# A change to a kernel

A Trainium2 kernel in Tile for eight cores. Each change is traced through the code before it is run; then its result is given, and at the end why.

## The inputs

From the reference program:

~~~python
D_MODEL = 1024
BATCH = 1
SEQ = 2048
DEPTH = 1
DEC_BATCH = 1
DEC_SEQ = 2048
PAST_LEN = 128
HEAD_DIM = 64
A_HEADS = 8
A_KV_HEADS = 2
A_GROUP = A_HEADS // A_KV_HEADS
B_HEADS = 8
A_WIDTH = A_HEADS * HEAD_DIM
A_KV_WIDTH = A_KV_HEADS * HEAD_DIM
B_WIDTH = B_HEADS * HEAD_DIM
MIX_WIDTH = A_WIDTH + B_WIDTH
WINDOW = 128
A_BLOCK = 128
ROT_DIM = HEAD_DIM // 4
ROPE_THETA = 500000.0
GRID_W = 64
NA_ROWS_MAX = 8
NA_COLS = 16
NA_COL_BLOCK = 16
NA_KEY_COLS = 32
NA_N_COL_BLOCKS = GRID_W // NA_COL_BLOCK
PLE_DIM = 256
EPS = 1e-6
IN_WIDTHS = (A_WIDTH, A_KV_WIDTH, A_KV_WIDTH, A_WIDTH, B_WIDTH, B_WIDTH, B_WIDTH, B_WIDTH)
IN_WIDTH = sum(IN_WIDTHS)
IN_SPLITS = [int(v) for v in np.cumsum(IN_WIDTHS)[:-1]]
kernel_name = 'hymba_style_window_gqa_neighbourhood_encoder'
_drawn_inputs = setup_float32
def setup_float32(seed: int = 0) -> dict:
    key = jax.random.key(0)
    ks = jax.random.split(key, 16)
    f32 = jnp.float32
    nrm = jax.random.normal
    return {
        'x_prompt': nrm(ks[0], (BATCH, SEQ, D_MODEL), f32),
        'x_sample': nrm(ks[1], (DEC_BATCH, DEC_SEQ, D_MODEL), f32),
        'p_prompt': nrm(ks[2], (DEPTH, BATCH, SEQ, PLE_DIM), f32),
        'p_sample': nrm(ks[3], (DEPTH, DEC_BATCH, DEC_SEQ, PLE_DIM), f32),
        'norm_w': 1.0 + 0.02 * nrm(ks[4], (DEPTH, D_MODEL), f32),
        'w_in': nrm(ks[5], (DEPTH, D_MODEL, IN_WIDTH), f32) * D_MODEL ** -0.5,
        'q_norm_a': 1.0 + 0.02 * nrm(ks[6], (DEPTH, HEAD_DIM), f32),
        'k_norm_a': 1.0 + 0.02 * nrm(ks[7], (DEPTH, HEAD_DIM), f32),
        'sink_a': 0.5 * nrm(ks[8], (DEPTH, A_HEADS), f32),
        'q_norm_b': 1.0 + 0.02 * nrm(ks[9], (DEPTH, HEAD_DIM), f32),
        'k_norm_b': 1.0 + 0.02 * nrm(ks[10], (DEPTH, HEAD_DIM), f32),
        'rpb_b': 0.1 * nrm(ks[11], (DEPTH, B_HEADS, 2 * NA_ROWS_MAX - 1, 2 * NA_COLS - 1), f32),
        'w_out': nrm(ks[12], (DEPTH, MIX_WIDTH, D_MODEL), f32) * MIX_WIDTH ** -0.5,
        'w_ple': nrm(ks[13], (DEPTH, PLE_DIM, D_MODEL), f32) * PLE_DIM ** -0.5,
        'w_ple_gate': nrm(ks[14], (DEPTH, D_MODEL, D_MODEL), f32) * D_MODEL ** -0.5,
    }
def setup_float32(seed=0):
    import zlib
    import numpy as np
    out = dict(_drawn_inputs(seed))
    spreads = {}
    factors = {'norm_w': 8.0,
     'q_norm_a': 8.0,
     'k_norm_a': 8.0,
     'sink_a': 8.0,
     'q_norm_b': 8.0,
     'k_norm_b': 8.0,
     'rpb_b': 8.0,
     'p_prompt': 3.543,
     'p_sample': 3.551,
     'w_ple': 3.537,
     'w_ple_gate': 5.069}
    for name, (base, spread) in spreads.items():
        noise = np.random.default_rng([zlib.crc32(name.encode()), seed]).standard_normal(out[name].shape)
        drawn = base * np.exp(spread * noise) if base else spread * noise
        out[name] = jnp.asarray(drawn.astype(out[name].dtype))
    for name, factor in factors.items():
        out[name] = (out[name] * factor).astype(out[name].dtype)
    return out
def setup_inputs():
    return {k: jnp.asarray(v).astype(jnp.bfloat16) for k, v in setup_float32(0).items()}
~~~

## The kernel

This version passes the check below.

~~~python
import numpy as np
import ml_dtypes
from contextlib import ExitStack
import concourse.bass as bass
import concourse.tile as tile
from concourse import mybir
from concourse.libnrt import (
    PhysicalAddress,
    get_dma_mask_from_physical,
    logical_to_physical_core_id,
)
BF = mybir.dt.bfloat16
F32 = mybir.dt.float32
HF = mybir.dt.float16
ACT = mybir.ActivationFunctionType
ALU = mybir.AluOpType
AX = mybir.AxisListType
NEG = -1e30
EPS = 1e-6
COLS = (384, 512, 512, 384)
VAR = (0, 1, 1, 2)
ROWS = (4, 8, 0, 12)
def input_shard_spec():
    return {}
def _tables():
    bf = ml_dtypes.bfloat16
    ident = np.eye(128, dtype=np.float32).astype(bf)
    inv = np.power(500000.0, -np.arange(0, 16, 2, dtype=np.float64) / 16.0)
    rope = np.zeros((8, 128, 4, 2, 16), np.float32)
    amask = np.full((8, 128, 3, 384), NEG, np.float32)
    bm = [np.full((8, 128, w), NEG, np.float32) for w in (384, 512, 384)]
    p = np.arange(128)
    for core in range(8):
        c = core % 4
        for j in range(4):
            pos = 512 * c + j * 128 + p
            ang = pos[:, None] * inv[None, :]
            rope[core, :, j, 0, :8] = np.cos(ang)
            rope[core, :, j, 0, 8:] = np.cos(ang)
            rope[core, :, j, 1, :8] = -np.sin(ang)
            rope[core, :, j, 1, 8:] = np.sin(ang)
        for v, j in enumerate((0, 1, 3)):
            q = 512 * c + 128 * j + p[:, None]
            k = 512 * c + 128 * (j - 1) + np.arange(384)[None, :]
            ok = (np.abs(k - q) <= 128) & (k >= 0) & (k < 2048)
            amask[core, :, v][ok] = 0.0
        rr, cc = p // 16, p % 16
        row = 8 * c + rr
        rs = np.clip(row - 4, 0, 24)[:, None]
        for v, n in enumerate((0, 1, 3)):
            ri, ci = [], []
            for s in (n, n + 1):
                c0, w = (0, 8) if s == 0 else ((56, 8) if s == 4 else (16 * s - 8, 16))
                for d in range(4):
                    ri.append(np.repeat(ROWS[d] + np.arange(4), w))
                    ci.append(np.tile(c0 + np.arange(w), 4))
            kr = (8 * c - 4 + np.concatenate(ri))[None, :]
            kc = np.concatenate(ci)[None, :]
            cs = np.clip(16 * n + cc - 8, 0, 48)[:, None]
            ok = (kr >= rs) & (kr < rs + 8) & (kc >= cs) & (kc < cs + 16)
            bm[v][core][ok] = 0.0
    bmask = np.concatenate(bm, axis=2)
    return (
        ident,
        rope.reshape(8 * 128, -1),
        amask.reshape(8 * 128, -1).astype(bf),
        bmask.reshape(8 * 128, -1).astype(bf),
    )
def kernel(tc, ins, outs):
    nc = tc.nc
    V, S, G, T, Y = nc.vector, nc.scalar, nc.gpsimd, nc.tensor, nc.sync
    pid = nc.partition_id()
    ident_np, rope_np, amask_np, bmask_np = _tables()
    ident_d = nc.inline_tensor(ident_np, name="c_ident")
    rope_d = nc.inline_tensor(rope_np, name="c_rope")
    amask_d = nc.inline_tensor(amask_np, name="c_amask")
    bmask_d = nc.inline_tensor(bmask_np, name="c_bmask")
    xs = (ins["x_prompt"][0], ins["x_sample"][0])
    ps = (ins["p_prompt"][0, 0], ins["p_sample"][0, 0])
    w_in = ins["w_in"][0]
    stag = nc.dram_tensor("stag", [2, 2048, 1024], BF)[:, :, :]
    rp = nc.dram_tensor("rp", [1, 136 + 3720 + 136], BF)[:, :]
    ud = nc.dram_tensor("ud", [16, 128, 32], BF)[:, :, :]
    with ExitStack() as es:
        pool = lambda name, bufs: es.enter_context(tc.sbuf_pool(name=name, bufs=bufs))
        psum = lambda name, bufs: es.enter_context(tc.psum_pool(name=name, bufs=bufs))
        cst = pool("cst", 1)
        big = pool("big", 1)
        xp = pool("xp", 2)
        sm = pool("sm", 4)
        wk = pool("wk", 2)
        fp = pool("fp", 4)
        sp = pool("sp", 3)
        pp = pool("pp", 3)
        pp2 = pool("pp2", 2)
        spp = psum("spp", 3)
        mmp = psum("mmp", 2)
        ptp = psum("ptp", 2)
        opp = psum("opp", 1)
        cidx = pid % 4
        def by_seq(emit):
            with tc.If(pid < 4) as cmp:
                emit(0)
            with cmp.Else():
                emit(1)
        def hand(name, dims):
            return bass.AP(tensor=ins[name], offset=0, ap=dims)
        warm = sm.tile([128, 1], F32, name="ss")
        V.memset(warm[:], 0.0)
        S.activation(out=warm[:], in_=warm[:], func=ACT.Exp)
        p_res = big.tile([128, 4, 256], BF, name="p_res")
        xn = big.tile([128, 4, 1024], BF, name="xg")
        def load_x(s):
            for j0, j1 in ((0, 1), (1, 2), (2, 4)):
                Y.dma_start(
                    out=xn[:, j0:j1, :],
                    in_=xs[s][bass.ds(cidx * 512 + 128 * j0, 128 * (j1 - j0)), :].rearrange("(j p) d -> p j d", p=128),
                )
        by_seq(load_x)
        ident = cst.tile([128, 128], BF, name="ident")
        S.dma_start(out=ident[:], in_=ident_d[:, :])
        identh = cst.tile([128, 128], HF, name="identh")
        V.tensor_copy(out=identh[:], in_=ident[:])
        nwb = cst.tile([128, 1024], BF, name="nwb")
        S.dma_start(out=nwb[:], in_=hand("norm_w", [[0, 128], [1, 1024]]))
        def wload(name, c0, n, eng, tag=None):
            tl = big.tile([128, 8, n], BF, name=tag or name)
            src = w_in.rearrange("(k p) n -> p k n", p=128)
            for h in range(2):
                eng.dma_start(out=tl[:, 4 * h : 4 * h + 4, :], in_=src[:, 4 * h : 4 * h + 4, c0 : c0 + n])
            return tl
        w_kva = wload("w_kva", 512, 256, Y)
        rope_t = cst.tile([128, 4, 2, 16], F32, name="rope_t")
        S.dma_start(out=rope_t[:].rearrange("p a b c -> p (a b c)"), in_=rope_d[bass.ds(pid * 128, 128), :])
        def bcast(name, n):
            tl = cst.tile([128, n], BF, name=name + "_b")
            G.dma_start(out=tl[:], in_=hand(name, [[0, 128], [1, n]]))
            return tl
        qnw = bcast("q_norm_a", 64)
        knw = bcast("k_norm_a", 64)
        sinkb = bcast("sink_a", 8)
        bw = cst.tile([128, 2], BF, name="bw")
        for i, nm in enumerate(("q_norm_b", "k_norm_b")):
            for h in range(2):
                G.dma_start(out=bw[64 * h : 64 * h + 64, i : i + 1], in_=hand(nm, [[1, 64], [1, 1]]))
        rpt = cst.tile([128, 136], BF, name="rpt")
        V.memset(rpt[:], 0.0)
        Y.dma_start(out=rp[:, 0:136], in_=rpt[0:1, :])
        Y.dma_start(out=rp[:, 3856:3992], in_=rpt[0:1, :])
        Y.dma_start(out=rp[:, 136:3856], in_=hand("rpb_b", [[0, 1], [1, 3720]]))
        w_qa = wload("w_qa", 0, 512, Y)
        Y.dma_start(
            out=ud.rearrange("c g u -> g c u"),
            in_=bass.AP(tensor=rp.tensor, offset=136 - 4 * 31 + 7, ap=[[31, 128], [-1, 16], [1, 32]]),
        )
        amask = cst.tile([128, 3, 384], BF, name="amask")
        Y.dma_start(out=amask[:].rearrange("p a b -> p (a b)"), in_=amask_d[bass.ds(pid * 128, 128), :])
        w_ga = wload("w_ga", 768, 512, Y)
        w_kvb = wload("w_kvb", 1792, 1024, Y, "w1024")
        R = big.tile([128, 8, 512], BF, name="ro")
        for rr in range(8):
            Y.dma_start(out=R[16 * rr : 16 * rr + 16, :, :], in_=bass.AP(tensor=ud.tensor, offset=32 * (7 - rr), ap=[[4096, 16], [480, 8], [1, 512]]))
        bmask = cst.tile([128, 1280], BF, name="bmask")
        Y.dma_start(out=bmask[:], in_=bmask_d[bass.ds(pid * 128, 128), :])
        w_qgb = big.tile([128, 8, 1024], BF, name="w1024b")
        wsrc = w_in.rearrange("(k p) n -> p k n", p=128)
        Y.dma_start(out=w_qgb[:, :, 0:512], in_=wsrc[:, :, 1280:1792])
        Y.dma_start(out=w_qgb[:, :, 512:1024], in_=wsrc[:, :, 2816:3328])
        wl = {}
        wl["w_ple"] = big.tile([128, 2, 1024], BF, name="w_ple")
        Y.dma_start(out=wl["w_ple"][:], in_=ins["w_ple"][0].rearrange("(k p) n -> p k n", p=128))
        wqk = cst.tile([128, 1], F32, name="wqk")
        V.tensor_tensor(out=wqk[:], in0=bw[:, 0:1], in1=bw[:, 1:2], op=ALU.mult)
        V.tensor_scalar(out=wqk[:], in0=wqk[:], scalar1=0.125, scalar2=None, op0=ALU.mult)
        sink = cst.tile([128, 8], F32, name="sink")
        nsink = cst.tile([128, 8], F32, name="nsink")
        V.tensor_copy(out=sink[:], in_=sinkb[:])
        V.tensor_scalar(out=nsink[:], in0=sinkb[:], scalar1=-1.0, scalar2=None, op0=ALU.mult)
        nhalf = cst.tile([128, 8], F32, name="nhalf")
        V.memset(nhalf[:], -0.5)
        wa = cst.tile([128, 2, 64], F32, name="wa")
        V.tensor_scalar(out=wa[:, 0, :], in0=qnw[:], scalar1=0.125, scalar2=None, op0=ALU.mult)
        V.tensor_copy(out=wa[:, 1, :], in_=knw[:])
        cw = cst.tile([128, 4, 2, 16], F32, name="cw")
        sw = cst.tile([128, 4, 2, 16], F32, name="sw")
        for i in range(2):
            wv = wa[:, i, 0:16].unsqueeze(1).to_broadcast([128, 4, 16])
            G.tensor_tensor(out=cw[:, :, i, :], in0=rope_t[:, :, 0, :], in1=wv, op=ALU.mult)
            for b in range(2):
                wv2 = wa[:, i, 8 - 8 * b : 16 - 8 * b].unsqueeze(1).to_broadcast([128, 4, 8])
                G.tensor_tensor(out=sw[:, :, i, 8 * b : 8 * b + 8], in0=rope_t[:, :, 1, 8 * b : 8 * b + 8], in1=wv2, op=ALU.mult)
        Tb = [cst.tile([128, 8, w], BF, name=f"T{v}") for v, w in enumerate((384, 512, 384))]
        def load_tok(dst, src):
            def emit(s):
                for rr in range(8):
                    Y.dma_start(
                        out=dst[16 * rr : 16 * rr + 16, :, :],
                        in_=src[s][bass.ds(cidx * 512 + 64 * rr, 64), :].rearrange("(n c) d -> c n d", c=16),
                    )
            by_seq(emit)
        def build_tables():
            R4 = R[:].rearrange("p h (i u) -> p h i u", u=32)
            for v, mo in ((0, 0), (1, 384), (2, 896)):
                off = 0
                for half in range(2):
                    w = 8 if (v, half) in ((0, 0), (2, 1)) else 16
                    u0 = 8 if (v, half) == (0, 0) else 16 * half
                    for d in range(4):
                        sl = slice(off, off + 4 * w)
                        V.tensor_tensor(
                            out=Tb[v][:, :, sl].rearrange("p h (r u) -> p h r u", u=w),
                            in0=R4[:, :, ROWS[d] : ROWS[d] + 4, u0 : u0 + w],
                            in1=bmask[:, mo + off : mo + off + 4 * w].rearrange("p (r u) -> p r u", u=w).unsqueeze(1).to_broadcast([128, 8, 4, w]),
                            op=ALU.add,
                        )
                        off += 4 * w
                        yield
        hTq = big.tile([128, 8, 512], HF, name="hTq")
        hTk = big.tile([128, 8, 512], HF, name="hTk")
        hTn = big.tile([128, 8, 512], HF, name="hx")
        kT = big.tile([128, 4, 4, 256], HF, name="kT")
        vo = big.tile([128, 3, 512], BF, name="vo")
        vh = big.tile([128, 3, 512], BF, name="vh")
        ve = big.tile([128, 2, 512], BF, name="ve")
        kva = big.tile([128, 6, 2, 128], HF, name="kva")
        qaT = big.tile([128, 4, 512], HF, name="qaT")
        qbT = big.tile([128, 4, 512], HF, name="qbT")
        def rstd(out, ssq, n, width):
            G.tensor_scalar(out=out, in0=ssq, scalar1=1.0 / n, scalar2=EPS, op0=ALU.mult, op1=ALU.add)
            G.tensor_tensor(out=out, in0=out, in1=nhalf[:, 0:width], op=ALU.pow)
        def norm_x(n):
            ss = sm.tile([128, 1], F32, name="ss")
            pj = xp.tile([128, 1024], BF, name="y")
            S.activation(out=pj[:], in_=xn[:, n, :], func=ACT.Square, accum_out=ss[:])
            rs = sm.tile([128, 1], F32, name="rs")
            rstd(rs[:], ss[:], 1024.0, 1)
            h = xp.tile([128, 1024], HF, name="h")
            V.scalar_tensor_tensor(out=h[:], in0=xn[:, n, :], scalar=rs[:], in1=nwb[:], op0=ALU.mult, op1=ALU.mult)
            pt = ptp.tile([128, 8, 128], HF, name="pt")
            for k in range(8):
                T.transpose(pt[:, k, :], h[:, 128 * k : 128 * k + 128], identh[:])
            S.copy(out=hTn[:, :, 128 * n : 128 * n + 128], in_=pt[:])
        def permute(n):
            for r in (2 * n, 2 * n + 1):
                src = hTn[:, :, 64 * r : 64 * r + 64]
                V.tensor_copy(out=hTk[:, :, 128:512].rearrange("p k (s r c) -> p k s r c", r=8, c=16)[:, :, :, r, :], in_=src[:, :, 8:56].rearrange("p k (s c) -> p k s c", c=16))
                V.tensor_copy(out=hTk[:, :, 0:128].rearrange("p k (e r c) -> p k e r c", e=2, c=8)[:, :, :, r, :], in_=src.rearrange("p k (e c) -> p k e c", c=8)[:, :, 0:8:7, :])
                V.tensor_copy(out=hTq[:].rearrange("p k (n r c) -> p k n r c", n=4, c=16)[:, :, :, r, :], in_=src.rearrange("p k (n c) -> p k n c", c=16))
        def proj(hT, t, w, c0, n):
            ps_ = mmp.tile([128, 512], F32, name="mm")
            for k in range(8):
                T.matmul(ps_[:, 0:n], hT[:, k, 128 * t : 128 * t + 128], w[:, k, c0 : c0 + n], start=(k == 0), stop=(k == 7))
            return ps_
        def head_rstd(ps_, nh):
            sq = wk.tile([128, 512], BF, name="sq")
            S.activation(out=sq[:, 0 : nh * 64], in_=ps_[:, 0 : nh * 64], func=ACT.Square)
            ss = sm.tile([128, 8], F32, name="hss")
            V.reduce_sum(out=ss[:, 0:nh], in_=sq[:, 0 : nh * 64].rearrange("p (h d) -> p h d", d=64), axis=AX.X)
            rs = sm.tile([128, 8], F32, name="hrs")
            rstd(rs[:, 0:nh], ss[:, 0:nh], 64.0, nh)
            return rs
        def apply_rstd(out, ps_, rs, nh):
            V.tensor_tensor(
                out=out.rearrange("p (h d) -> p h d", d=64),
                in0=ps_[:, 0 : nh * 64].rearrange("p (h d) -> p h d", d=64),
                in1=rs[:, 0:nh].unsqueeze(2).to_broadcast([128, nh, 64]),
                op=ALU.mult,
            )
        def b_v(s):
            vp = proj(hTk, s, w_kvb, 512, 512)
            if s:
                S.copy(out=vo[:, s - 1, :], in_=vp[:])
            else:
                S.copy(out=ve[0:64, 0, :], in_=vp[0:64, :])
                S.copy(out=ve[0:64, 1, :], in_=vp[64:128, :])
        def b_k(s):
            kp = proj(hTk, s, w_kvb, 0, 512)
            rs = head_rstd(kp, 8)
            kn = wk.tile([128, 512], HF, name="kn")
            apply_rstd(kn[:], kp, rs, 8)
            pt = ptp.tile([128, 8, 128], HF, name="pt")
            for i in range(4):
                T.transpose(pt[:, i, :], kn[:, 128 * i : 128 * i + 128], identh[:])
            if s:
                V.tensor_copy(out=kT[:, 0:2, :, 64 * s - 32 : 64 * s + 32], in_=pt[:, 0:4, :].rearrange("p i (d c) -> p d i c", d=2))
            else:
                for e in range(2):
                    V.tensor_copy(
                        out=kT[:, 0:2, :, 224 * e : 224 * e + 32],
                        in_=pt[:, 0:4, 64 * e : 64 * e + 64].rearrange("p i (d c) -> p d i c", d=2),
                    )
        def silu_gate(out, ps_):
            th = fp.tile([128, 512], F32, name="f")
            S.activation(out=th[:], in_=ps_[:], func=ACT.Tanh, scale=0.5)
            V.scalar_tensor_tensor(out=out, in0=th[:], scalar=1.0, in1=ps_[:], op0=ALU.add, op1=ALU.mult)
        def rope_apply(dst, src, j, i, nh):
            ni = nh // 2
            d4 = dst.rearrange("p (i a d) -> p a i d", a=2, d=64)
            s4 = src.rearrange("p (a i d) -> p a i d", a=2, d=64)
            def wb(row, n):
                return row.unsqueeze(1).unsqueeze(1).to_broadcast([128, 2, ni, n])
            G.tensor_tensor(out=d4[:, :, :, 16:64], in0=s4[:, :, :, 16:64], in1=wb(wa[:, i, 16:64], 48), op=ALU.mult)
            ta = sm.tile([128, 2, 4, 16], F32, name="ta")
            tb = sm.tile([128, 2, 4, 16], F32, name="tb")
            V.tensor_tensor(out=ta[:, :, 0:ni, :], in0=s4[:, :, :, 0:16], in1=wb(cw[:, j, i, :], 16), op=ALU.mult)
            for b in range(2):
                V.tensor_tensor(out=tb[:, :, 0:ni, 8 * b : 8 * b + 8], in0=s4[:, :, :, 8 - 8 * b : 16 - 8 * b], in1=wb(sw[:, j, i, 8 * b : 8 * b + 8], 8), op=ALU.mult)
            V.tensor_tensor(out=d4[:, :, :, 0:16], in0=ta[:, :, 0:ni, :], in1=tb[:, :, 0:ni, :], op=ALU.add)
        def a_kv(j):
            kv = proj(hTn, j, w_kva, 0, 256)
            S.copy(out=kva[:, j + 1, 1, :], in_=kv[:, 128:256])
            rs = head_rstd(kv, 2)
            kf = fp.tile([128, 512], F32, name="f")
            apply_rstd(kf[:, 0:128], kv, rs, 2)
            kb = wk.tile([128, 128], HF, name="kb")
            rope_apply(kb[:], kf[:, 0:128], j, 1, 2)
            pt = ptp.tile([128, 8, 128], HF, name="pt")
            T.transpose(pt[:, 0, :], kb[:], identh[:])
            S.copy(out=kva[:, j + 1, 0, :], in_=pt[:, 0, :])
        def a_q(j):
            qp = proj(hTn, j, w_qa, 0, 512)
            rq = head_rstd(qp, 8)
            qf = fp.tile([128, 512], F32, name="f")
            apply_rstd(qf[:], qp, rq, 8)
            qb_ = wk.tile([128, 512], HF, name="kn")
            rope_apply(qb_[:], qf[:], j, 0, 8)
            pt = ptp.tile([128, 8, 128], HF, name="pt")
            for i in range(4):
                T.transpose(pt[:, i, :], qb_[:, 128 * i : 128 * i + 128], identh[:])
            V.tensor_copy(out=qaT[:, :, 128 * j : 128 * j + 128], in_=pt[:, 0:4, :])
        def a_g(j, gab):
            gp = proj(hTn, j, w_ga, 0, 512)
            silu_gate(gab[:, j, :], gp)
        def b_q(n):
            qp = proj(hTq, n, w_qgb, 0, 512)
            rq = head_rstd(qp, 8)
            qn = wk.tile([128, 512], HF, name="kn")
            apply_rstd(qn[:], qp, rq, 8)
            pt = ptp.tile([128, 8, 128], HF, name="pt")
            for i in range(4):
                T.transpose(pt[:, i, :], qn[:, 128 * i : 128 * i + 128], identh[:])
            S.activation(out=qbT[:, :, 128 * n : 128 * n + 128], in_=pt[:, 0:4, :], func=ACT.Copy, scale=wqk[:])
        def b_g(n, gab):
            gp = proj(hTq, n, w_qgb, 512, 512)
            silu_gate(gab[:, 4 + n, :], gp)
        class Tile_:
            pass
        def begin():
            t = Tile_()
            t.nm = sm.tile([128, 8], F32, name="nm")
            t.den = sm.tile([128, 8], F32, name="den")
            return t
        def stage_s(t, it):
            it.pb = []
            for h in it.heads:
                s_ps = spp.tile([128, 512], F32, name="s")
                it.qk(h, s_ps)
                kw = 128 * it.nch
                s_sb = sp.tile([128, 512], F32, name="s_sb")
                V.tensor_tensor_reduce(
                    out=s_sb[:, 0:kw], in0=s_ps[:, 0:kw], in1=it.tbl(h), scale=-1.0, scalar=it.init(h),
                    op0=ALU.add, op1=ALU.min, accum_out=t.nm[:, h : h + 1],
                )
                pb = pp.tile([128, 512], BF, name="pb")
                S.activation(out=pb[:, 0:kw], in_=s_sb[:, 0:kw], func=ACT.Exp, scale=-1.0, bias=t.nm[:, h : h + 1], accum_out=t.den[:, h : h + 1])
                it.pb.append(pb)
        def stage_t(t, it):
            pt = ptp.tile([128, 8, 128], BF, name="pt")
            for a in range(2):
                for i in range(it.nch):
                    T.transpose(pt[:, a * it.nch + i, :], it.pb[a][:, 128 * i : 128 * i + 128], ident[:])
            it.pts = pp2.tile([128, 8, 128], BF, name="pts")
            n2 = 2 * it.nch
            if it.idx % 2:
                S.copy(out=it.pts[:, 0:n2, :], in_=pt[:, 0:n2, :])
            else:
                V.tensor_copy(out=it.pts[:, 0:n2, :], in_=pt[:, 0:n2, :])
        def stage_o(t, it):
            if it.idx == 0:
                t.o = opp.tile([128, 512], F32, name="o")
            for a, h in enumerate(it.heads):
                for i in range(it.nch):
                    T.matmul(t.o[:, h * 64 : h * 64 + 64], it.pts[:, a * it.nch + i, :], it.pv(h, i), start=(i == 0), stop=(i == it.nch - 1))
            if it.idx == 3:
                t.fin(t)
        def attn_fin(t, g, store, sinkden=None):
            rd = sm.tile([128, 8], F32, name="rd")
            if sinkden is not None:
                V.tensor_tensor(out=t.den[:], in0=t.den[:], in1=sinkden[:], op=ALU.add)
            V.tensor_scalar(out=t.den[:], in0=t.den[:], scalar1=2.0, scalar2=None, op0=ALU.mult)
            V.reciprocal(out=rd[:], in_=t.den[:])
            gr = fp.tile([128, 512], F32, name="f")
            G.tensor_tensor(out=gr[:].rearrange("p (h d) -> p h d", d=64), in0=g.rearrange("p (h d) -> p h d", d=64), in1=rd[:].unsqueeze(2).to_broadcast([128, 8, 64]), op=ALU.mult)
            ob = wk.tile([128, 512], BF, name="ob")
            V.tensor_tensor(out=ob[:], in0=t.o[:], in1=gr[:], op=ALU.mult)
            pt = ptp.tile([128, 8, 128], BF, name="pt")
            for i in range(4):
                T.transpose(pt[:, i, :], ob[:, 128 * i : 128 * i + 128], ident[:])
            store(pt)
        def make_a(j, gab, oT):
            t = begin()
            mv = 0 if j == 0 else (2 if j == 3 else 1)
            def qk(h, s_ps):
                r0, i = 64 * (h // 4), h % 4
                T.matmul(s_ps[:, 0:384], qaT[r0 : r0 + 64, i, 128 * j : 128 * j + 128], kva[r0 : r0 + 64, j : j + 3, 0, :], start=True, stop=True)
            def fin(t):
                sd = sm.tile([128, 8], F32, name="sd")
                V.tensor_tensor(out=sd[:], in0=t.nm[:], in1=sink[:], op=ALU.add)
                S.activation(out=sd[:], in_=sd[:], func=ACT.Exp)
                def store(pt):
                    for r in range(2):
                        dst = oT()[:, 0:4, :].rearrange("p i (n r c) -> p i n r c", n=4, r=8)[:, :, :, 2 * j + r, :]
                        src = pt[:, 0:4, 64 * r : 64 * r + 64].rearrange("p i (n c) -> p i n c", n=4)
                        S.copy(out=dst, in_=src)
                attn_fin(t, gab[:, j, :], store, sd)
            t.fin = fin
            for i in range(4):
                it = Tile_()
                it.heads, it.qk, it.nch, it.idx = (i, i + 4), qk, 3, i
                it.tbl = lambda h: amask[:, mv, :]
                it.init = lambda h: nsink[:, h : h + 1]
                it.pv = lambda h, ch: kva[:, j + ch, 1, 64 * (h // 4) : 64 * (h // 4) + 64]
                yield t, it
        def make_b(n, gab, oT):
            t = begin()
            v = VAR[n]
            def qk(h, s_ps):
                r0, i = 64 * (h % 2), h // 2
                lhsT = qbT[r0 : r0 + 64, i, 128 * n : 128 * n + 128]
                k4 = kT[r0 : r0 + 64, :, i, :]
                if n == 0:
                    segs = ((0, 128, k4[:, :, 0:32]), (128, 384, k4[:, :, 32:96]))
                elif n == 3:
                    segs = ((0, 256, k4[:, :, 160:224]), (256, 384, k4[:, :, 224:256]))
                else:
                    segs = ((0, 512, k4[:, :, 64 * n - 32 : 64 * n + 96].rearrange("p d (s c) -> p s d c", s=2)),)
                for a, b, rhs in segs:
                    T.matmul(s_ps[:, a:b], lhsT, rhs, start=True, stop=True)
            chunks = []
            for s in (n, n + 1):
                if s == 0:
                    chunks.append(ve[:, 0, :])
                elif s == 4:
                    chunks.append(ve[:, 1, :])
                else:
                    chunks += [vo[:, s - 1, :], vh[:, s - 1, :]]
            def fin(t):
                def store(pt):
                    S.copy(out=oT()[:, 4:8, 128 * n : 128 * n + 128], in_=pt[:, 0:4, :])
                attn_fin(t, gab[:, 4 + n, :], store)
            t.fin = fin
            for i in range(4):
                it = Tile_()
                it.heads, it.qk, it.nch, it.idx = (2 * i, 2 * i + 1), qk, len(chunks), i
                it.tbl = lambda h: Tb[v][:, h, :]
                it.init = lambda h: 3e38
                it.pv = lambda h, ch: chunks[ch][:, 64 * h : 64 * h + 64]
                yield t, it
        def final(n, oT):
            x2 = xp.tile([128, 1024], BF, name="h")
            for hf in range(2):
                sl = slice(512 * hf, 512 * hf + 512)
                ps_ = mmp.tile([128, 512], F32, name="mm")
                for k in range(8):
                    T.matmul(ps_[:], oT[:, k, 128 * n : 128 * n + 128], wl["w_out"][:, k, sl], start=(k == 0), stop=(k == 7))
                V.tensor_tensor(out=x2[:, sl], in0=ps_[:], in1=xq[:, n, sl], op=ALU.add)
                yield
            pt2 = ptp.tile([128, 8, 128], BF, name="pt")
            for k in range(2):
                T.transpose(pt2[:, k, :], p_res[:, n, 128 * k : 128 * k + 128], ident[:])
            pT = wk.tile([128, 2, 128], BF, name="pT")
            S.copy(out=pT[:], in_=pt2[:, 0:2, :])
            pt = ptp.tile([128, 8, 128], BF, name="pt")
            for k in range(8):
                T.transpose(pt[:, k, :], x2[:, 128 * k : 128 * k + 128], ident[:])
            x2T = xp.tile([128, 8, 128], BF, name="x2T")
            S.copy(out=x2T[:], in_=pt[:])
            y = xp.tile([128, 1024], BF, name="y")
            for hf in range(2):
                sl = slice(512 * hf, 512 * hf + 512)
                gp = mmp.tile([128, 512], F32, name="mm")
                for k in range(8):
                    T.matmul(gp[:], x2T[:, k, :], wl["w_ple_gate"][:, k, sl], start=(k == 0), stop=(k == 7))
                th = fp.tile([128, 512], F32, name="f")
                S.activation(out=th[:], in_=gp[:], func=ACT.Tanh, scale=0.5)
                pl = mmp.tile([128, 512], F32, name="mm")
                for k in range(2):
                    T.matmul(pl[:], pT[:, k, :], wl["w_ple"][:, k, sl], start=(k == 0), stop=(k == 1))
                u = fp.tile([128, 512], F32, name="f")
                V.scalar_tensor_tensor(out=u[:], in0=th[:], scalar=1.0, in1=pl[:], op0=ALU.add, op1=ALU.mult)
                V.scalar_tensor_tensor(out=y[:, sl], in0=u[:], scalar=0.5, in1=x2[:, sl], op0=ALU.mult, op1=ALU.add)
                if n == 3 or hf == 1:
                    send_out(n, y, hf if n == 3 else None)
                yield
        def phys(arm, dst):
            return logical_to_physical_core_id((arm.logical % 128) - arm.logical % 8 + dst, arm.node_id_4 & 1, trn_type="TRN2")
        def fan_in(arm, dst, srcs):
            return sum(get_dma_mask_from_physical(phys(arm, q), phys(arm, dst)).bit_count() for q in srcs)
        def route(arm, dst):
            ph = phys(arm, dst)
            return dict(
                pid=PhysicalAddress.from_phys(ph).pnc,
                routing_id=arm.pa.rid,
                dma_engine_mask=get_dma_mask_from_physical(arm.pa.phys, ph),
            )
        def halo_send(cc, sem, moves):
            for arm in tc.SwitchCoreId([mybir.EngineType.Pool], n=256):
                r = arm.logical % 8
                q, c = r & 4, r & 3
                up, dn = route(arm, q + (c + 1) % 4), route(arm, q + (c + 3) % 4)
                for to_up, dst, src in moves:
                    cc.remote_dma(dst, src, remote_sem=sem, **(up if to_up else dn))
        def halo_wait(cc, sem, times, acquire):
            for arm in tc.SwitchCoreId([mybir.EngineType.Pool], n=256):
                r = arm.logical % 8
                q, c = r & 4, r & 3
                cc.wait_inc(sem, times * fan_in(arm, r, (q + (c + 1) % 4, q + (c + 3) % 4)), acquire=acquire)
        sv = stag.rearrange("s (c r w) d -> (s c) r w d", c=4, r=8)
        with tc.collective(replica_groups=[list(range(8))], shared_outs=[stag, kT[:], vh[:], ve[:], kva[:]], sems=7) as cc:
            def send_out(n, y, hf):
                sl = slice(0, 1024) if hf is None else slice(512 * hf, 512 * hf + 512)
                for arm in tc.SwitchCoreId([mybir.EngineType.Pool], n=256):
                    r = arm.logical % 8
                    cc.remote_dma(sv[r, :, 16 * n : 16 * n + 16, sl], y[:, sl], remote_sem=cc.sems[n + (hf or 0)], **route(arm, 0))
            def store_out(n, hf=None):
                sl = slice(0, 1024) if hf is None else slice(512 * hf, 512 * hf + 512)
                for arm in tc.SwitchCoreId([mybir.EngineType.Pool], n=256):
                    if arm.logical % 8 == 0:
                        cc.wait_inc(cc.sems[n + (hf or 0)], fan_in(arm, 0, range(8)), acquire=[stag])
                for s in range(2):
                    src = stag[s].rearrange("(b w) d -> b w d", w=64)[:, 16 * n : 16 * n + 16, sl]
                    dst = outs[s][0].rearrange("(b w) d -> b w d", w=64)[:, 16 * n : 16 * n + 16, sl]
                    Y.dma_start(out=dst, in_=src, cond=pid == 0)
            def send_b():
                halo_send(cc, cc.sems[5], (
                    (1, kT[:, 2], kT[:, 1]),
                    (0, kT[:, 3], kT[:, 0]),
                    (1, vh[0:64], vo[64:128]),
                    (0, vh[64:128], vo[0:64]),
                    (1, ve[64:96], ve[32:64]),
                    (0, ve[96:128], ve[0:32]),
                ))
            for j in range(4):
                norm_x(j)
                if j:
                    a_kv(j - 1)
            a_kv(3)
            halo_send(cc, cc.sems[6], (
                (1, kva[:, 0], kva[:, 4]),
                (0, kva[:, 5], kva[:, 1]),
            ))
            for j in (1, 2, 0, 3):
                a_q(j)
                permute(j)
            gab = big.tile([128, 8, 512], BF, name="xg")
            tables = build_tables()
            def late_loads():
                nonlocal xq
                load_tok(p_res, ps)
                xq = big.tile([128, 4, 1024], BF, name="hx")
                load_tok(xq, xs)
            def w_late(name, tag):
                wl[name] = big.tile([128, 8, 1024], BF, name=tag)
                Y.dma_start(out=wl[name][:], in_=ins[name][0].rearrange("(k p) n -> p k n", p=128))
            xq = None
            oT = None
            def fillers():
                a_g(1, gab)
                yield
                b_k(1)
                yield
                b_v(1)
                yield
                a_g(2, gab)
                yield
                for s in (2, 3, 0):
                    b_k(s)
                    yield
                    b_v(s)
                    if s == 0:
                        send_b()
                        w_late("w_out", "w1024")
                    yield
                a_g(0, gab)
                yield
                a_g(3, gab)
                late_loads()
                yield
                for n in range(4):
                    b_q(n)
                    yield
                    b_g(n, gab)
                    if n == 3:
                        w_late("w_ple_gate", "w1024b")
                    yield
            fl = fillers()
            def items():
                for j in (1, 2, 0, 3):
                    yield from make_a(j, gab, lambda: oT)
                for n in range(4):
                    yield from make_b(n, gab, lambda: oT)
            fins = []
            hist = []
            gens = []
            step = 0
            oT_box = []
            src = None
            while True:
                if src is None:
                    src = items()
                if step < 4:
                    for x in range(6):
                        next(tables, None)
                if step == 4:
                    next(tables, None)
                    oT = big.tile([128, 8, 512], BF, name="ro")
                cur = next(src, None)
                if step == 8:
                    halo_wait(cc, cc.sems[6], 1, [kva[:]])
                if step == 16:
                    halo_wait(cc, cc.sems[5], 3, [kT[:], vh[:], ve[:]])
                if cur:
                    stage_s(*cur)
                if next(fl, 0) == 0 and step >= 22:
                    if not gens and len(fins) < 4:
                        gens.append(final(len(fins), oT))
                        fins.append(1)
                    if gens and next(gens[0], 0) == 0:
                        gens.pop()
                        if len(fins) > 1:
                            store_out(len(fins) - 2)
                        if len(fins) < 4:
                            gens.append(final(len(fins), oT))
                            fins.append(1)
                            next(gens[0])
                hist.append(cur)
                if step >= 1 and hist[step - 1]:
                    stage_t(*hist[step - 1])
                if step >= 2 and hist[step - 2]:
                    stage_o(*hist[step - 2])
                step += 1
                if step >= 34 and len(fins) == 4 and not gens:
                    break
            store_out(3, 0)
            store_out(3, 1)
~~~

## The check

Each version is built for the chip and then run in the instruction-level simulator with its race detector on. The run must end, and the outputs must be finite and agree with the reference within bounds. A version can fail by a data race, a semaphore race, a deadlock, NaN or inf, wrong values, a read of memory that it has not written, or a refusal by the build. The simulator fills memory that was never written with NaN and refuses most reads of bytes that still belong to an earlier tile. Tile gives a tile its slot at its first write; tiles of one tag take their slots in the order in which the code first writes them, while other ready work may be reordered; a deadlock over slots is found when the kernel is built.

## Change 1, to the kernel above

~~~diff
--- before.py
+++ after.py
@@ -139,10 +139,6 @@
         qnw = bcast("q_norm_a", 64)
         knw = bcast("k_norm_a", 64)
         sinkb = bcast("sink_a", 8)
-        bw = cst.tile([128, 2], BF, name="bw")
-        for i, nm in enumerate(("q_norm_b", "k_norm_b")):
-            for h in range(2):
-                G.dma_start(out=bw[64 * h : 64 * h + 64, i : i + 1], in_=hand(nm, [[1, 64], [1, 1]]))
         rpt = cst.tile([128, 136], BF, name="rpt")
         V.memset(rpt[:], 0.0)
         Y.dma_start(out=rp[:, 0:136], in_=rpt[0:1, :])
@@ -156,6 +152,10 @@
         amask = cst.tile([128, 3, 384], BF, name="amask")
         Y.dma_start(out=amask[:].rearrange("p a b -> p (a b)"), in_=amask_d[bass.ds(pid * 128, 128), :])
         w_ga = wload("w_ga", 768, 512, Y)
+        bw = cst.tile([128, 2], BF, name="bw")
+        for i, nm in enumerate(("q_norm_b", "k_norm_b")):
+            for h in range(2):
+                Y.dma_start(out=bw[64 * h : 64 * h + 64, i : i + 1], in_=hand(nm, [[1, 64], [1, 1]]))
         w_kvb = wload("w_kvb", 1792, 1024, Y, "w1024")
         R = big.tile([128, 8, 512], BF, name="ro")
         for rr in range(8):
@@ -176,8 +176,6 @@
         nsink = cst.tile([128, 8], F32, name="nsink")
         V.tensor_copy(out=sink[:], in_=sinkb[:])
         V.tensor_scalar(out=nsink[:], in0=sinkb[:], scalar1=-1.0, scalar2=None, op0=ALU.mult)
-        nhalf = cst.tile([128, 8], F32, name="nhalf")
-        V.memset(nhalf[:], -0.5)
         wa = cst.tile([128, 2, 64], F32, name="wa")
         V.tensor_scalar(out=wa[:, 0, :], in0=qnw[:], scalar1=0.125, scalar2=None, op0=ALU.mult)
         V.tensor_copy(out=wa[:, 1, :], in_=knw[:])
@@ -225,15 +223,14 @@
         kva = big.tile([128, 6, 2, 128], HF, name="kva")
         qaT = big.tile([128, 4, 512], HF, name="qaT")
         qbT = big.tile([128, 4, 512], HF, name="qbT")
-        def rstd(out, ssq, n, width):
-            G.tensor_scalar(out=out, in0=ssq, scalar1=1.0 / n, scalar2=EPS, op0=ALU.mult, op1=ALU.add)
-            G.tensor_tensor(out=out, in0=out, in1=nhalf[:, 0:width], op=ALU.pow)
+        def rstd(out, ssq):
+            G.tensor_scalar(out=out, in0=ssq, scalar1=EPS, scalar2=-0.5, op0=ALU.add, op1=ALU.pow)
         def norm_x(n):
             ss = sm.tile([128, 1], F32, name="ss")
             pj = xp.tile([128, 1024], BF, name="y")
-            S.activation(out=pj[:], in_=xn[:, n, :], func=ACT.Square, accum_out=ss[:])
+            S.activation(out=pj[:], in_=xn[:, n, :], func=ACT.Square, scale=1.0 / 32.0, accum_out=ss[:])
             rs = sm.tile([128, 1], F32, name="rs")
-            rstd(rs[:], ss[:], 1024.0, 1)
+            rstd(rs[:], ss[:])
             h = xp.tile([128, 1024], HF, name="h")
             V.scalar_tensor_tensor(out=h[:], in0=xn[:, n, :], scalar=rs[:], in1=nwb[:], op0=ALU.mult, op1=ALU.mult)
             pt = ptp.tile([128, 8, 128], HF, name="pt")
@@ -253,11 +250,11 @@
             return ps_
         def head_rstd(ps_, nh):
             sq = wk.tile([128, 512], BF, name="sq")
-            S.activation(out=sq[:, 0 : nh * 64], in_=ps_[:, 0 : nh * 64], func=ACT.Square)
+            S.activation(out=sq[:, 0 : nh * 64], in_=ps_[:, 0 : nh * 64], func=ACT.Square, scale=0.125)
             ss = sm.tile([128, 8], F32, name="hss")
             V.reduce_sum(out=ss[:, 0:nh], in_=sq[:, 0 : nh * 64].rearrange("p (h d) -> p h d", d=64), axis=AX.X)
             rs = sm.tile([128, 8], F32, name="hrs")
-            rstd(rs[:, 0:nh], ss[:, 0:nh], 64.0, nh)
+            rstd(rs[:, 0:nh], ss[:, 0:nh])
             return rs
         def apply_rstd(out, ps_, rs, nh):
             V.tensor_tensor(
@@ -278,17 +275,19 @@
             rs = head_rstd(kp, 8)
             kn = wk.tile([128, 512], HF, name="kn")
             apply_rstd(kn[:], kp, rs, 8)
-            pt = ptp.tile([128, 8, 128], HF, name="pt")
-            for i in range(4):
-                T.transpose(pt[:, i, :], kn[:, 128 * i : 128 * i + 128], identh[:])
-            if s:
-                V.tensor_copy(out=kT[:, 0:2, :, 64 * s - 32 : 64 * s + 32], in_=pt[:, 0:4, :].rearrange("p i (d c) -> p d i c", d=2))
-            else:
-                for e in range(2):
-                    V.tensor_copy(
-                        out=kT[:, 0:2, :, 224 * e : 224 * e + 32],
-                        in_=pt[:, 0:4, 64 * e : 64 * e + 64].rearrange("p i (d c) -> p d i c", d=2),
-                    )
+            def tail():
+                pt = ptp.tile([128, 8, 128], HF, name="pt")
+                for i in range(4):
+                    T.transpose(pt[:, i, :], kn[:, 128 * i : 128 * i + 128], identh[:])
+                if s:
+                    V.tensor_copy(out=kT[:, 0:2, :, 64 * s - 32 : 64 * s + 32], in_=pt[:, 0:4, :].rearrange("p i (d c) -> p d i c", d=2))
+                else:
+                    for e in range(2):
+                        V.tensor_copy(
+                            out=kT[:, 0:2, :, 224 * e : 224 * e + 32],
+                            in_=pt[:, 0:4, 64 * e : 64 * e + 64].rearrange("p i (d c) -> p d i c", d=2),
+                        )
+            return tail
         def silu_gate(out, ps_):
             th = fp.tile([128, 512], F32, name="f")
             S.activation(out=th[:], in_=ps_[:], func=ACT.Tanh, scale=0.5)
@@ -314,9 +313,11 @@
             apply_rstd(kf[:, 0:128], kv, rs, 2)
             kb = wk.tile([128, 128], HF, name="kb")
             rope_apply(kb[:], kf[:, 0:128], j, 1, 2)
-            pt = ptp.tile([128, 8, 128], HF, name="pt")
-            T.transpose(pt[:, 0, :], kb[:], identh[:])
-            S.copy(out=kva[:, j + 1, 0, :], in_=pt[:, 0, :])
+            def tail():
+                pt = ptp.tile([128, 8, 128], HF, name="pt")
+                T.transpose(pt[:, 0, :], kb[:], identh[:])
+                S.copy(out=kva[:, j + 1, 0, :], in_=pt[:, 0, :])
+            return tail
         def a_q(j):
             qp = proj(hTn, j, w_qa, 0, 512)
             rq = head_rstd(qp, 8)
@@ -324,10 +325,12 @@
             apply_rstd(qf[:], qp, rq, 8)
             qb_ = wk.tile([128, 512], HF, name="kn")
             rope_apply(qb_[:], qf[:], j, 0, 8)
-            pt = ptp.tile([128, 8, 128], HF, name="pt")
-            for i in range(4):
-                T.transpose(pt[:, i, :], qb_[:, 128 * i : 128 * i + 128], identh[:])
-            V.tensor_copy(out=qaT[:, :, 128 * j : 128 * j + 128], in_=pt[:, 0:4, :])
+            def tail():
+                pt = ptp.tile([128, 8, 128], HF, name="pt")
+                for i in range(4):
+                    T.transpose(pt[:, i, :], qb_[:, 128 * i : 128 * i + 128], identh[:])
+                V.tensor_copy(out=qaT[:, :, 128 * j : 128 * j + 128], in_=pt[:, 0:4, :])
+            return tail
         def a_g(j, gab):
             gp = proj(hTn, j, w_ga, 0, 512)
             silu_gate(gab[:, j, :], gp)
@@ -336,10 +339,12 @@
             rq = head_rstd(qp, 8)
             qn = wk.tile([128, 512], HF, name="kn")
             apply_rstd(qn[:], qp, rq, 8)
-            pt = ptp.tile([128, 8, 128], HF, name="pt")
-            for i in range(4):
-                T.transpose(pt[:, i, :], qn[:, 128 * i : 128 * i + 128], identh[:])
-            S.activation(out=qbT[:, :, 128 * n : 128 * n + 128], in_=pt[:, 0:4, :], func=ACT.Copy, scale=wqk[:])
+            def tail():
+                pt = ptp.tile([128, 8, 128], HF, name="pt")
+                for i in range(4):
+                    T.transpose(pt[:, i, :], qn[:, 128 * i : 128 * i + 128], identh[:])
+                S.activation(out=qbT[:, :, 128 * n : 128 * n + 128], in_=pt[:, 0:4, :], func=ACT.Copy, scale=wqk[:])
+            return tail
         def b_g(n, gab):
             gp = proj(hTq, n, w_qgb, 512, 512)
             silu_gate(gab[:, 4 + n, :], gp)
@@ -389,10 +394,10 @@
                 V.tensor_tensor(out=t.den[:], in0=t.den[:], in1=sinkden[:], op=ALU.add)
             V.tensor_scalar(out=t.den[:], in0=t.den[:], scalar1=2.0, scalar2=None, op0=ALU.mult)
             V.reciprocal(out=rd[:], in_=t.den[:])
-            gr = fp.tile([128, 512], F32, name="f")
-            G.tensor_tensor(out=gr[:].rearrange("p (h d) -> p h d", d=64), in0=g.rearrange("p (h d) -> p h d", d=64), in1=rd[:].unsqueeze(2).to_broadcast([128, 8, 64]), op=ALU.mult)
+            on = wk.tile([128, 512], BF, name="on")
+            V.tensor_tensor(out=on[:].rearrange("p (h d) -> p h d", d=64), in0=t.o[:].rearrange("p (h d) -> p h d", d=64), in1=rd[:].unsqueeze(2).to_broadcast([128, 8, 64]), op=ALU.mult)
             ob = wk.tile([128, 512], BF, name="ob")
-            V.tensor_tensor(out=ob[:], in0=t.o[:], in1=gr[:], op=ALU.mult)
+            V.tensor_tensor(out=ob[:], in0=on[:], in1=g, op=ALU.mult)
             pt = ptp.tile([128, 8, 128], BF, name="pt")
             for i in range(4):
                 T.transpose(pt[:, i, :], ob[:, 128 * i : 128 * i + 128], ident[:])
@@ -531,27 +536,38 @@
                     src = stag[s].rearrange("(b w) d -> b w d", w=64)[:, 16 * n : 16 * n + 16, sl]
                     dst = outs[s][0].rearrange("(b w) d -> b w d", w=64)[:, 16 * n : 16 * n + 16, sl]
                     Y.dma_start(out=dst, in_=src, cond=pid == 0)
+            def send_e():
+                halo_send(cc, cc.sems[5], (
+                    (1, ve[64:96], ve[32:64]),
+                    (0, ve[96:128], ve[0:32]),
+                ))
             def send_b():
                 halo_send(cc, cc.sems[5], (
                     (1, kT[:, 2], kT[:, 1]),
                     (0, kT[:, 3], kT[:, 0]),
                     (1, vh[0:64], vo[64:128]),
                     (0, vh[64:128], vo[0:64]),
-                    (1, ve[64:96], ve[32:64]),
-                    (0, ve[96:128], ve[0:32]),
+                ))
+            late = []
+            def defer(tail, depth):
+                late.append(tail)
+                while len(late) > depth:
+                    late.pop(0)()
+            def send_a():
+                halo_send(cc, cc.sems[6], (
+                    (1, kva[:, 0], kva[:, 4]),
+                    (0, kva[:, 5], kva[:, 1]),
                 ))
             for j in range(4):
                 norm_x(j)
-                if j:
-                    a_kv(j - 1)
-            a_kv(3)
-            halo_send(cc, cc.sems[6], (
-                (1, kva[:, 0], kva[:, 4]),
-                (0, kva[:, 5], kva[:, 1]),
-            ))
+            for j in (0, 3, 1, 2):
+                defer(a_kv(j), 2)
             for j in (1, 2, 0, 3):
-                a_q(j)
+                defer(a_q(j), 2)
+                if j == 2:
+                    send_a()
                 permute(j)
+            defer(lambda: None, 1)
             gab = big.tile([128, 8, 512], BF, name="xg")
             tables = build_tables()
             def late_loads():
@@ -567,29 +583,32 @@
             def fillers():
                 a_g(1, gab)
                 yield
-                b_k(1)
-                yield
-                b_v(1)
+                b_v(0)
+                send_e()
+                yield
+                defer(b_k(0), 1)
                 yield
                 a_g(2, gab)
                 yield
-                for s in (2, 3, 0):
-                    b_k(s)
+                for s in (1, 2, 3):
+                    b_v(s)
                     yield
-                    b_v(s)
-                    if s == 0:
-                        send_b()
+                    defer(b_k(s), 1)
+                    if s == 3:
+                        defer(send_b, 1)
                         w_late("w_out", "w1024")
                     yield
                 a_g(0, gab)
+                defer(lambda: None, 0)
                 yield
                 a_g(3, gab)
                 late_loads()
                 yield
                 for n in range(4):
-                    b_q(n)
+                    tail = b_q(n)
                     yield
                     b_g(n, gab)
+                    tail()
                     if n == 3:
                         w_late("w_ple_gate", "w1024b")
                     yield
~~~

### Trace

1. Hunks in order.
- `bw` (cst): its four loads move from the `G` queue to `Y`, after `w_ga`.
- `nhalf` is removed. `rstd` becomes one `G.tensor_scalar` with add, then pow.
- `norm_x` squares with `scale=1.0 / 32.0`, `head_rstd` with `scale=0.125`.
- `b_k`, `a_kv`, `a_q`, `b_q` return a `tail` holding the transposes (tag `pt`) and the copy into `kT`, `kva`, `qaT`, `qbT`.
- `attn_fin`: `gr` (tag `f`) goes; `on` (wk, bf16) comes.
- `send_e` is split from `send_b`, both on `cc.sems[5]`; `send_a` on `cc.sems[6]`.
- `late`/`defer` are new; the kv order becomes 0, 3, 1, 2; `fillers` is reordered.

2. `bw`. The writes still stand before `V.tensor_tensor(out=wqk[:], in0=bw[:, 0:1]...`. The four pieces cover partitions 0-63 and 64-127 of both columns. Dtype is bf16 to bf16, so no cast demands the GpSimd queue. Every byte has a writer before the read.

3. `rstd`. Old value: (ss/n + EPS)^-0.5. New: the square of x/32 is x²/1024, and of 0.125x is x²/64, so the sum is already the mean; `op0=ALU.add` EPS, `op1=ALU.pow` -0.5. The value is the same, and the scales are powers of two. Operands are SBUF fp32 on GpSimd, with no PSUM. `pow` already ran on this engine in `G.tensor_tensor`; the Trainium skill does not list pow for the two-immediate form, and no printed line forbids it. Both callers pass two arguments, and no reader of `nhalf` is left.

4. `attn_fin`. `on` = `t.o` (PSUM) times `rd` broadcast over 64; one PSUM input, on VectorE, output to SBUF. Then `ob` = `on` * `g`, where `g` is `gab[:, j, :]` or `gab[:, 4 + n, :]`, [128, 512] bf16. `rd` is 1/(2·den), so the gate's half survives. The extra bf16 rounding is about 0.4% at most per element, the size of the rounding `ob` already takes.

5. Space in bytes per partition.
- cst: 30568 before, about 30536 now.
- big: 128000.
- xp: 12288.
- sm, with small tiles padded to 32: 5120.
- wk: 2·(1024+1024+256+1024+512+1024) = 9728.
- fp 8192, sp 6144, pp 3072, pp2 4096.

The sum is 207176 against about 208 KiB = 212992. Some 5.8 KB remain, more than the padding of a few small cst tiles needs. PSUM is still 3+2+2+1 = 8 banks.

6. Run `defer` by hand for kv, depth 2. a_kv(0): late [k0]. a_kv(3): [k0, k3]. a_kv(1): three entries, pop k0. a_kv(2): pop k3, leaving [k1, k2]. `kb` has 2 slots, yet the third `kb` is written by `rope_apply` inside a_kv(1), before tail k0 stands in the code. Does that lock? The third `kb` waits for the transpose of the first. That transpose, on TensorE, needs `kb` one (already written) and a `pt` slot, whose earlier holders are norm_x tiles freed by `S.copy(out=hTn...`. Neither depends on the third `kb`. In TensorE code order it follows only a_kv(1)'s `proj`, which writes an `mm` bank freed by ScalarE/VectorE readers ahead of the blocked `kb` writes. The wait ends.

7. a_q, same depth. a_q(1) pops k1; a_q(2) pops k2, leaving [q1, q2]. a_q(0) writes the third `kn` tile (2 slots) before tail q1. Its slot needs q1's transpose, which needs `qb_` of q1 and a `pt` slot held by kv tails that ScalarE empties. VectorE's blocked add into `qb_` three stands before the copy of q1's `pt` into `qaT`, but it needs only the transpose, not that copy. For q2, `pt` reuses the slot of k2, freed by `S.copy`. a_q(3) likewise needs only q2's transpose. `defer(lambda: None, 1)` then pops q0 and q3. No cycle of slots forms.

8. Is `kva` complete at `send_a`? It runs at the second a_q trip, after k0, k3, k1, k2 have all been emitted. Its sources `kva[:, 4]` and `kva[:, 1]` are j=3 and j=0; plane 1 was written in the a_kv bodies, plane 0 in the tails. Everything ahead of it can finish without q1 or q2's tail, so even treating the Switch block as a barrier blocks nothing.

9. Fillers, with late [λ]. Step 1: b_v(0) writes `ve[0:64]`, then `send_e` reads `ve[32:64]` and `ve[0:32]`. Step 2: b_k(0), pop λ. Step 5: b_k(1), pop tail 0. Step 7: b_k(2), pop tail 1. Step 9: b_k(3), pop tail 2; then `defer(send_b, 1)` pops tail 3, leaving [send_b]. Step 10: `defer(lambda: None, 0)` pops `send_b`, then λ. At most two `kn` tiles live ahead of a pop. All four `kT` writers and all of `vo` precede `send_b`.

10. `w_late("w_out", "w1024")` at step 9 follows the last reader of `w_kvb`, b_k(3)'s `proj`; b_v(3) was step 8. The single slot's release covers all of them.

11. Semaphore 5. Previously each neighbour made three sends; now one from `send_e` plus two from `send_b`. `halo_wait(cc, cc.sems[5], 3, ...)` therefore still equals the full count, and only the whole sum meets it. Could early `ve` arrivals collide? Remote pieces land in `ve[64:128]`; the local copies write `ve[0:64]`, and nothing reads the upper half before step 16. kT planes 2:4 are remote, 0:2 local. Semaphore 6 keeps one send per neighbour.

12. Consumers. make_a(1) at step 0 reads `kva` blocks 1-3 and `qaT` for j=1, all emitted before the loop. make_a(0) starts at step 8, after the wait. b_q tails fall at steps 13, 15, 17, 19; items for n start at 16, 20, 24, 28. Each `qbT` slice is written first. The filler total is still 20 steps, before the threshold 22.

13. Weighing: the riskiest new accesses are the third `kb` and `kn` tiles, written ahead of the tails that free their slots. They close because `T.transpose(pt[:, 0, :], kb[:], identh[:])` and its a_q counterpart depend on nothing behind those writes. The split count closes at 1+2=3. A small doubt stays over the immediate pow form and the space margin. The forecast is a pass.

Verdict before the run: it passes the check (chance of passing: 85 in 100).

### Result

The version was refused by the build.

~~~text
AssertionError: tensor_scalar on nc.gpsimd: op0=add and op1=pow must each be one of bypass, add, subtract, mult, max, min, is_equal, is_gt, is_ge, is_le, is_lt, the Pool engine's TENSOR_SCALAR op set (neuron-cc: NCC_IXCG966 "Instruction engine check failed (Pool)"; a bit-vector op pair is a Vector-engine-only form there, NCC_IBIR766). not_equal and the bit-vector ops run on nc.vector.tensor_scalar; divide, pow, mod and abs_max on neither engine's tensor_scalar
~~~

## Trying a fix

The message refuses `op0=add` with `op1=pow` in `tensor_scalar` on `nc.gpsimd`. Step 3 of the trace held the doubt about pow with two immediates but took the form as allowed. A repair must take pow out of `tensor_scalar`, which neither engine allows it, and keep the folded scales: `tensor_tensor` with `nhalf` does both.

~~~diff
--- before.py
+++ after.py
@@ -177,4 +177,6 @@
         V.tensor_copy(out=sink[:], in_=sinkb[:])
         V.tensor_scalar(out=nsink[:], in0=sinkb[:], scalar1=-1.0, scalar2=None, op0=ALU.mult)
+        nhalf = cst.tile([128, 8], F32, name="nhalf")
+        V.memset(nhalf[:], -0.5)
         wa = cst.tile([128, 2, 64], F32, name="wa")
         V.tensor_scalar(out=wa[:, 0, :], in0=qnw[:], scalar1=0.125, scalar2=None, op0=ALU.mult)
@@ -224,6 +226,7 @@
         qaT = big.tile([128, 4, 512], HF, name="qaT")
         qbT = big.tile([128, 4, 512], HF, name="qbT")
-        def rstd(out, ssq):
-            G.tensor_scalar(out=out, in0=ssq, scalar1=EPS, scalar2=-0.5, op0=ALU.add, op1=ALU.pow)
+        def rstd(out, ssq, width):
+            G.tensor_scalar(out=out, in0=ssq, scalar1=EPS, scalar2=None, op0=ALU.add)
+            G.tensor_tensor(out=out, in0=out, in1=nhalf[:, 0:width], op=ALU.pow)
         def norm_x(n):
             ss = sm.tile([128, 1], F32, name="ss")
@@ -231,5 +234,5 @@
             S.activation(out=pj[:], in_=xn[:, n, :], func=ACT.Square, scale=1.0 / 32.0, accum_out=ss[:])
             rs = sm.tile([128, 1], F32, name="rs")
-            rstd(rs[:], ss[:])
+            rstd(rs[:], ss[:], 1)
             h = xp.tile([128, 1024], HF, name="h")
             V.scalar_tensor_tensor(out=h[:], in0=xn[:, n, :], scalar=rs[:], in1=nwb[:], op0=ALU.mult, op1=ALU.mult)
@@ -255,5 +258,5 @@
             V.reduce_sum(out=ss[:, 0:nh], in_=sq[:, 0 : nh * 64].rearrange("p (h d) -> p h d", d=64), axis=AX.X)
             rs = sm.tile([128, 8], F32, name="hrs")
-            rstd(rs[:, 0:nh], ss[:, 0:nh])
+            rstd(rs[:, 0:nh], ss[:, 0:nh], nh)
             return rs
         def apply_rstd(out, ps_, rs, nh):
~~~

`add` is in the message's list and the `tensor_tensor` pow on GpSimd is the form of the passing kernel, so the refusal should go. `nhalf` adds 32 bytes to the trace's 207176, still below about 208 KiB. The build stopped early, so the deferred tails, the third `kb` and `kn` tiles and the split sends on `cc.sems[5]` are untested; traced by hand, they close. The single-immediate form on GpSimd is a small further risk. Chance of passing: 87 in 100.

The patched version passed the check.

The run confirms that the refusal is gone and nothing behind it fails; the patched version was not run on a chip. The patch cures the fault for the check. It gives up the single-instruction `rstd` and the removal of `nhalf`, and keeps the folded scales. No other `pow` in a `tensor_scalar` is printed. The forecast's "207176" takes over step 5's low figure: the tiles come to 207208, and with `nhalf` to 207240.

## Why change 1 failed

Legality belongs to an instruction on an engine, not to an operation alone; the rule comes from the message, so moving the fused line to VectorE would be refused too. Before the change, the `tensor_scalar` carried `mult` and `add`, and the power took its exponent from `nhalf` in a `G.tensor_tensor`. The change deleted the tile and made the exponent an immediate.

On a chip. The build refuses this version, so no program exists and nothing reaches a chip.

The trace in hindsight. Step 3 went wrong. It closed on "no printed line forbids it" and on "`pow` already ran on this engine in `G.tensor_tensor`", which carries legality from one instruction to another without a check. The printed kernel gave a warning: the old `rstd` kept a constant tile of -0.5 and a second Pool instruction for the power, where a second `tensor_scalar` with -0.5 as an immediate would have needed no tile had it accepted `pow`. It does not spell out the op list; only the message does.

Step 13 named the `kb` and `kn` slots as the riskiest accesses and left the `pow` form within "a small doubt". The patched version keeps those deferred tails, which bears out steps 6 and 7, and keeps the 1+2=3 count of step 11. Step 5's two cst figures are each 32 bytes low: without padding the tiles add up to 30600 before the change and 30568 after it, and the repair's `nhalf` brings back 30600; the margin is barely altered.

To carry over. When a change fuses a `tensor_tensor` op into a `tensor_scalar` immediate, check the op against that instruction's own list for that engine: `pow` is accepted in Pool's `tensor_tensor` and refused in `tensor_scalar` on both Pool and VectorE.
